# A change to a kernel

A Trainium2 kernel in Tile. Each change is traced through the code before it is run; then its result is given, and at the end why.

## The inputs

From the reference program:

~~~python
D_MODEL = 1024
BATCH = 1
SEQ = 256
DEPTH = 1
N_MIXERS = 4
NORM_EPS = 1e-6
NEG_INF = -1e30
F32 = jnp.float32
MOBA_HEADS = 16
MOBA_HEAD_DIM = D_MODEL // MOBA_HEADS
MOBA_BLOCK = 256
MOBA_TOPK = 3
MOBA_Q_CHUNK = 16
RWKV_HEAD_DIM = 64
RWKV_HEADS = D_MODEL // RWKV_HEAD_DIM
RWKV_DECAY_LORA = 64
RWKV_AAA_LORA = 64
RWKV_GATE_LORA = 160
RWKV_GN_EPS = 64e-5
RWKV_N_MIX = 6
SSD_D_INNER = 2 * D_MODEL
SSD_HEAD_DIM = 64
SSD_HEADS = SSD_D_INNER // SSD_HEAD_DIM
SSD_GROUPS = 4
SSD_STATE = 128
SSD_CONV = 4
SSD_CHUNK = 128
SSD_CONV_DIM = SSD_D_INNER + 2 * SSD_GROUPS * SSD_STATE
SSD_IN_DIM = SSD_D_INNER + SSD_CONV_DIM + SSD_HEADS
SSD_NORM_EPS = 1e-5
CONF_KERNEL = 31
CONF_LN_EPS = 1e-5
D_FF = 2816
FFN_CONV = 3
HEAD_DIM = 64
N_SB_HEADS = 8
N_FOX_HEADS = 8
SB_WIDTH = N_SB_HEADS * HEAD_DIM
FOX_WIDTH = N_FOX_HEADS * HEAD_DIM
MIX_WIDTH = SB_WIDTH + FOX_WIDTH
IN_WIDTH = 3 * SB_WIDTH + 3 * FOX_WIDTH + N_FOX_HEADS
BLOCK_Q = 128
N_MOD = 9
EPS = 1e-6
def setup_inputs(seed=0):
    out = dict(first_inputs(seed))
    for name, value in second_inputs(seed + 1).items():
        if name != "x":
            out[name + "_2"] = value
    return out
def setup_inputs(seed=0):
    import zlib
    import numpy as np
    out = dict(_drawn_inputs(seed))
    spreads = {}
    factors = {'norm_mix': 6.647,
     'norm_ffn': 3.605,
     'ffn_conv_b': 6.878,
     'b_mod_2': 3.667,
     'g_ffn1_2': 6.365,
     'g_mix_2': 4.587,
     'g_q_2': 8.0,
     'g_k_2': 8.0,
     'g_ffn2_2': 7.975}
    for name, (base, spread) in spreads.items():
        noise = np.random.default_rng([zlib.crc32(name.encode()), seed]).standard_normal(out[name].shape)
        drawn = base * np.exp(spread * noise) if base else spread * noise
        out[name] = jnp.asarray(drawn.astype(out[name].dtype))
    for name, factor in factors.items():
        out[name] = (out[name] * factor).astype(out[name].dtype)
    return out
~~~

## The kernel

This version passes the check below. Parts that the changes do not touch are left out, as marked.

~~~python
from contextlib import ExitStack
import numpy as np
import concourse.bass as bass
import concourse.tile as tile
from concourse import mybir
from concourse.masks import make_identity
from concourse._compat import with_exitstack
F32 = mybir.dt.float32
# ... lines 9 to 14 stand in the diff
KT = D // P
NJ = 2816 // P
NPAIR = 8
PC = 1024
# ... lines 19 to 43 stand in the diff
for _n, _w in (("nm", 8), ("nf", 8), ("nfin", 8), ("g1", 8), ("gm", 8), ("g2", 8), ("bmod", 72),
               ("gq", 4), ("gk", 4), ("cw0", 44), ("cw1", 44), ("cw2", 44), ("cb", 44), ("bf", 1)):
    VEC[_n] = (_off, _w)
    _off += _w
NVEC = _off
@with_exitstack
def block_kernel(ctx: ExitStack, tc: tile.TileContext, xT, vec, crep, wstream, wf, wmod, out):
    nc = tc.nc
    act, dve, pool, pe = nc.scalar, nc.vector, nc.gpsimd, nc.tensor
    const = ctx.enter_context(tc.tile_pool(name="const", bufs=1))
    work = ctx.enter_context(tc.tile_pool(name="work", bufs=2))
    wpool = ctx.enter_context(tc.tile_pool(name="wpool", bufs=3))
    psum = ctx.enter_context(tc.tile_pool(name="psum", bufs=4, space=bass.MemoryType.PSUM))
    uid = [0]
    def nm(s):
        uid[0] += 1
# ... lines 60 to 71 stand in the diff
        pe.matmul(o, lhsT, rhs, start=start, stop=stop, skip_group_check=True)
    def mm3(o, sh, sl, mh, ml, start=False, stop=False):
        mm(o, sh, mh, start=start)
# ... lines 75 to 125 stand in the diff
        return const.tile([P, 1536], dt, tag=tag, name=nm(tag), bufs=1)
    vh, vl = [None, None], [None, None]
    def v_alloc():
        for i in range(2):
            for lst, tag in ((vh, "va" if i == 0 else "vb"), (vl, "vc" if i == 0 else "vd")):
                lst[i] = big(tag, F32R).rearrange("p (t a f) -> p t a f", t=2, a=4)
                pool.memset(f32(lst[i][:, :, :, 64:128]), 0.0)
    ident = const.tile([P, P], F32, tag="ident", name="ident")
    make_identity(nc, ident)
    identr = const.tile([P, P], F32R, tag="identr", name="identr")
    dve.tensor_copy(identr, ident)
    ones = const.tile([P, P], F32, tag="ones", name="ones")
# ... lines 138 to 142 left out
    for o in (0, 256):
        pool.affine_select(out=cmask[:, o : o + P], in_=cmask[:, o : o + P], compare_op=ALU.is_ge,
                           fill=BIG, base=0, pattern=[[-1, P]], channel_multiplier=1)
    tmp = wt(384)
    pool.memset(tmp, 0.0)
    for o in (0, 256):
        pool.affine_select(out=tmp[:, o : o + P], in_=tmp[:, o : o + P], compare_op=ALU.is_gt,
                           fill=-BIG, base=0, pattern=[[1, P]], channel_multiplier=-1)
    smask = const.tile([P, 384], F32R, tag="smask", name="smask")
# ... lines 152 to 154 left out
    pool.affine_select(out=tmp2[:, 0:P], in_=tmp2[:, 0:P], compare_op=ALU.is_ge,
                       fill=0.0, base=0, pattern=[[-1, P]], channel_multiplier=1)
    ntri = const.tile([P, 256], F32R, tag="ntri", name="ntri")
    dve.tensor_copy(ntri, tmp2)
    ctri = const.tile([P, 256], F32, tag="ctri", name="ctri")
    pool.memset(ctri, 1.0)
    pool.affine_select(out=ctri[:, 0:P], in_=ctri[:, 0:P], compare_op=ALU.is_ge,
                       fill=0.0, base=0, pattern=[[1, P]], channel_multiplier=-1)
    hsel = const.tile([P, 2], F32, tag="hsel", name="hsel")
    pool.memset(hsel, 1.0)
    pool.affine_select(out=hsel[:, 0:1], in_=hsel[:, 0:1], compare_op=ALU.is_ge,
# ... lines 166 to 194 stand in the diff
            mstate["loaded"] += 1
    def mod_steps(k):
        for _ in range(k):
            i = mstate["done"]
            if i >= 72:
                return
            mod_load(i + 3)
            dve.scalar_tensor_tensor(out=raw[("m", i)], in0=raw[("m", i)], scalar=1.0, in1=cst["c"],
                                     op0=ALU.mult, op1=ALU.mult, accum_out=modacc[:, i : i + 1])
            mstate["done"] += 1
    gm = {}
    def mod_vectors(s, gname):
        o = 24 * s
        dve.tensor_tensor(out=mod[:, o : o + 16], in0=modacc[:, o : o + 16],
                          in1=vcol("bmod", o, 16), op=ALU.add)
        a = const.tile([P, 8], F32, tag=f"ga{s}", name=f"ga{s}")
        dve.scalar_tensor_tensor(out=a, in0=mod[:, o + 8 : o + 16], scalar=1.0, in1=vcol(gname, 0, 8),
                                 op0=ALU.add, op1=ALU.mult)
        gm[s] = (a, mod[:, o : o + 8])
    def mod_gate(s, f):
        o = 24 * s + 16
        dve.tensor_tensor(out=mod[:, o : o + 8], in0=modacc[:, o : o + 8],
                          in1=vcol("bmod", o, 8), op=ALU.add)
        g = const.tile([P, 8], F32, tag=f"gate{s}", name=f"gate{s}")
        dve.tensor_scalar(g, mod[:, o : o + 8], 1.0, f, op0=ALU.add, op1=ALU.mult)
        return g
    def sumsq(b, col, k, scale=1.0):
        sq = wt(T)
        act.activation(sq, x[:, k], AF.Square, scale=scale)
        for i in range(2):
            mm(b[:, col + i : col + i + 1], sq[:, i * P : (i + 1) * P], ones[:, 0:1],
# ... lines 226 to 243 stand in the diff
            dve.scalar_tensor_tensor(out=t, in0=x[:, k], scalar=g[:, k : k + 1], in1=row,
                                     op0=ALU.mult, op1=ALU.mult)
            if shift is None:
                act.copy(hh[:, k], t)
                dve.tensor_tensor(out=hl[:, k], in0=t, in1=f32(hh[:, k]), op=ALU.subtract)
            else:
# ... lines 250 to 267 stand in the diff
            o = acc[m // 2][:, (m % 2) * T : (m % 2) * T + T]
            c = slice(m * P, (m + 1) * P)
            mm3(o, wh[:, c], wl[:, c], ah, al, start=(first and m % 2 == 0), stop=last)
    def two_tiles(b, pa, pb):
        ws = (weights(pa), weights(pb))
        for k in range(KT):
            c = slice(k * P, (k + 1) * P)
# ... lines 275 to 286 stand in the diff
                for s in range(2):
                    act.activation(cc[:, s], b[:, s * T : (s + 1) * T], AF.Identity,
                                   bias=vcol("cb", s * NJ + j), scale=vcol("cw2", s * NJ + j))
                for s in range(2):
                    for tap in (1, 2):
                        dve.scalar_tensor_tensor(
                            out=cc[:, s, tap:], in0=b[:, s * T : (s + 1) * T - tap],
                            scalar=vcol(f"cw{2 - tap}", s * NJ + j), in1=cc[:, s, tap:],
                            op0=ALU.mult, op1=ALU.add)
                act.activation(sg, cc[:, 0], AF.Silu)
                dve.tensor_tensor(out=a, in0=sg, in1=cc[:, 1], op=ALU.mult)
            else:
                act.activation(sg, b[:, 0:T], AF.Silu)
                dve.tensor_tensor(out=a, in0=b[:, T : 2 * T], in1=sg, op=ALU.mult)
            act.copy(ah, a)
            dve.tensor_tensor(out=al, in0=a, in1=f32(ah), op=ALU.subtract)
            per_unit(j)
            if pend is not None:
# ... lines 305 to 312 stand in the diff
            wh, wl = weights((w, "v", 4 * c + i))
            for kk in range(2):
                k = 2 * i + kk
                r = slice(kk * 512, (kk + 1) * 512)
                for t in range(2):
                    o = bs[t]
                    tk = slice(t * P, (t + 1) * P)
                    mm(o, hh[:, k, tk], wh[:, r], start=(k == 0))
                    mm(o, hh[:, k, tk], wl[:, r])
                    mm(o, hl[:, k, tk], wh[:, r], stop=(k == KT - 1))
        for t in range(2):
            src = bs[t].rearrange("p (a s f) -> p a s f", a=4, s=2)
            for s in range(2):
                oh = vh[c][:, t, :, s * 128 : s * 128 + 64]
                ol = vl[c][:, t, :, s * 128 : s * 128 + 64]
                act.copy(oh, src[:, :, s])
                dve.tensor_tensor(out=ol, in0=src[:, :, s], in1=f32(oh), op=ALU.subtract)
    def qk_tiles(w, p):
        b = bank()
# ... lines 332 to 339 stand in the diff
        act.copy(qh[:, 1], b[:, T : 2 * T])
        dve.scalar_tensor_tensor(out=ql[:, 0], in0=b[:, 0:T], scalar=scale, in1=f32(qh[:, 0]),
                                 op0=ALU.mult, op1=ALU.subtract)
        dve.tensor_tensor(out=ql[:, 1], in0=b[:, T : 2 * T], in1=f32(qh[:, 1]), op=ALU.subtract)
        return qh, ql
    def qk_normed(b, fp, gq, gk):
        sq, qk = wt(), wt()
        act.activation(sq, b, AF.Square)
        act.copy(qk, b)
        s = bank()
        for c in range(4):
            mm(s[:, 2 * c : 2 * c + 2], sq[:, c * P : (c + 1) * P], hsel, start=(c == 0), stop=True)
        u = work.tile([P, 8], F32, tag="hu", name=nm("hu"))
        dve.tensor_scalar(u, s[:, 0:8], 1.0 / 64, EPS, op0=ALU.mult, op1=ALU.add)
        r = work.tile([P, 8], F32, tag="hr", name=nm("hr"))
        pool.tensor_tensor(out=r, in0=u, in1=mhalf, op=ALU.pow)
        re = wt().rearrange("p (c f) -> p c f", c=8)
# ... lines 357 to 364 stand in the diff
                                     op0=ALU.mult, op1=ALU.mult)
        qh, ql = qk_tile_pair()
        act.copy(qh.rearrange("p a b -> p (a b)"), qk)
        dve.tensor_tensor(out=ql.rearrange("p a b -> p (a b)"), in0=qk,
                          in1=f32(qh.rearrange("p a b -> p (a b)")), op=ALU.subtract)
# ... lines 370 to 386 stand in the diff
            mm(b[:, P:384], fk, ftr[:, 0:T], stop=True)
        sm = wt(384)
        mn = work.tile([P, 2], F32, tag="mn", name=nm("mn"), bufs=4)
        for t, (o, n) in enumerate(((0, P), (P, T))):
            dve.tensor_tensor_reduce(sm[:, o : o + n], b[:, o : o + n], cmask[:, o : o + n], 1.0, 3.0e38,
                                     ALU.add, ALU.min, mn[:, t : t + 1])
        if fq is not None:
            mz = work.tile([P, 2], F32, tag="mz", name=nm("mz"), bufs=4)
            pool.tensor_tensor(out=mz, in0=mn, in1=fq, op=ALU.subtract)
            mn = work.tile([P, 2], F32, tag="mn2", name=nm("mn2"), bufs=4)
            pool.tensor_tensor(out=mn, in0=mz, in1=fq, op=ALU.add)
        pr = wt(384)
        sums = work.tile([P, 2], F32, tag="sums", name=nm("sums"), bufs=4)
        for t, (o, n) in enumerate(((0, P), (P, T))):
            act.activation(pr[:, o : o + n], sm[:, o : o + n], AF.Exp, bias=mn[:, t : t + 1], scale=-1.0,
                           accum_out=sums[:, t : t + 1])
        rs = work.tile([P, 2], F32, tag="rs", name=nm("rs"), bufs=4)
        dve.reciprocal(rs, sums)
        for t, (o, n) in enumerate(((0, P), (P, T))):
# ... lines 406 to 412 stand in the diff
        return split384(b[:, 0:384])
    def split384(src):
        ph, pl = rt(), rt()
# ... lines 416 to 444 stand in the diff
    def attend(pts, pair):
        c, a = pair // 4, pair % 4
# ... lines 447 to 477 stand in the diff
        act.copy(wfh, wfs)
        dve.tensor_tensor(out=wfl, in0=wfs, in1=f32(wfh), op=ALU.subtract)
        b = bank()
        for k in range(KT):
            mm3(b[0:8, 0:T], wfh[:, k], wfl[:, k], hh[:, k], hl[:, k], start=(k == 0), stop=(k == KT - 1))
        y = work.tile([8, T], F32, tag="fy", name="fy", bufs=1)
        e = work.tile([8, T], F32, tag="fe", name="fe", bufs=1)
        bf = vcol("bf")[0:8]
        act.activation(e, b[0:8, 0:T], AF.Abs, bias=bf)
        dve.tensor_scalar(y, b[0:8, 0:T], bf, 0.0, op0=ALU.add, op1=ALU.min)
        act.activation(e, e, AF.Exp, scale=-1.0)
        act.activation(e, e, AF.Ln, bias=1.0)
# ... lines 490 to 496 left out
        mm(f[:, 0:8], ctri[:, 0:P], lf40[:, 0, 0:8], start=True, stop=True)
        mm(f[:, 8:16], ctri[:, P:T], lf40[:, 0, 0:8])
        mm(f[:, 8:16], ctri[:, 0:P], lf40[:, 1, 0:8], stop=True)
        fq = work.tile([P, 2, 8], F32, tag="fq", name="fq", bufs=1)
        dve.tensor_copy(fq.rearrange("p i h -> p (i h)"), f[:, 0:16])
        g = bank()
        mm(g[0:40, 0:T], lf40[:, 0], ctri, start=True)
        mm(g[0:40, P:T], lf40[:, 1], ctri[:, 0:P], stop=True)
        th = work.tile([40, T], F32R, tag="fth", name="fth", bufs=1)
        act.copy(th, g[0:40, 0:T])
# ... lines 507 to 592 stand in the diff
    return w[:, c0 : c0 + P].reshape(KT, P, P).transpose(1, 0, 2).reshape(P, PC)
def layout(inputs):
    g = {k: np.asarray(v) for k, v in inputs.items()}
    xT = np.ascontiguousarray(g["x"][0].T.reshape(KT, P, T).transpose(1, 0, 2))
    cw = g["ffn_conv_w"][0]
    bf = np.zeros((P, 1), np.float32)
    bf[0:8, 0] = g["b_f_2"][0]
    vec = np.concatenate(
# ... lines 601 to 603 left out
        axis=1)
# ... lines 605 to 615 left out
    def piece(pc):
        w, kind, i = pc
        if w == "a":
            if kind == "v":
                return vpiece(wqkv, 2 * D + 512 * (i // 4), i % 4)
            if kind == "o":
                return wo[i * P : (i + 1) * P]
            return _cols(wqkv, (0 if kind == "q" else D) + i * P)
        if w == "b":
            if kind == "v":
                return vpiece(win, 1024 + 1536 * (i // 4), i % 4)
            h = SB_FOX[i]
            if kind == "o":
                return wo2[h * P : (h + 1) * P]
            base = (0 if kind == "q" else 512) + (h * P if h < 4 else 1536 + (h - 4) * P)
            return _cols(win, base)
        gate, up, down = ff[w]
        if kind == "d":
# ... lines 634 to 644 stand in the diff
def kernel(**inputs):
    import concourse.bacc as _bacc
    import concourse.tile as _tile
    from concourse import mybir as _mybir
    from concourse.bass_utils import run_bass_kernel_spmd as _run
    nc = _bacc.Bacc("TRN2", target_bir_lowering=False, num_devices=1)
    arrays, args = {}, []
    for name, a in layout(inputs).items():
        arrays[f"in_{name}_dram"] = a
        args.append(nc.dram_tensor(f"in_{name}_dram", a.shape, _mybir.dt.from_np(a.dtype), kind="ExternalInput").ap())
    args.append(nc.dram_tensor("out_0_dram", (P, KT, T), _mybir.dt.float32, kind="ExternalOutput").ap())
# ... lines 656 to 660 left out
~~~

## The check

Each version is built for the chip and then run in the instruction-level simulator with its race detector on. The run must end, and the outputs must be finite and agree with the reference within bounds. A version can fail by a data race, a semaphore race, a deadlock, NaN or inf, wrong values, a read of memory that it has not written, or a refusal by the build. The simulator fills memory that was never written with NaN and refuses most reads of bytes that still belong to an earlier tile. Tile gives a tile its slot at its first write; tiles of one tag take their slots in the order in which the code first writes them, while other ready work may be reordered; a deadlock over slots is found when the kernel is built. The race detector takes semaphore waits and drains, with what follows from them, as order. Queue order serves between TensorE's matmuls and transposes, except in the row-tile case below; on another engine it does not order a compute instruction's write after an earlier compute instruction's read, whatever the distance. It also counts as data races, when nothing orders them, two engines on one PSUM bank and 32-partition quadrant, reads included; two matmuls from different row tiles of one tiling mode into one bank and quadrant; and two Pool instructions in which different Q7 cores both read or both write the same 16 partitions, the cores being counted from each operand's start partition. A wait on an engine's compute instruction covers its earlier compute instructions. Most reads of SBUF or PSUM bytes last written under another tensor's name are refused, padding included.

## Change 1, to the kernel above

~~~diff
--- before.py
+++ after.py
@@ -9,6 +9,7 @@
 F32R = mybir.dt.float32r
 AF = mybir.ActivationFunctionType
 ALU = mybir.AluOpType
+AX = mybir.AxisListType
 P = 128
 T = 256
 D = 1024
@@ -19,25 +20,25 @@
 EPS = 1e-6
 BIG = float(2.0**100)
 def _stream():
-    groups = []
+    s = []
     for w in ("a", "b"):
-        groups.append([(w, "q", 0), (w, "k", 0)])
-        groups.append([(w, "v", i) for i in range(2)])
-        groups.append([(w, "v", i) for i in range(2, 4)])
-        for p in range(1, NPAIR):
-            groups.append([(w, "q", p), (w, "k", p)] + ([(w, "o", p - 2)] if p > 1 else []))
-            if p == (3 if w == "a" else 2):
-                groups.append([(w, "v", i) for i in range(4, 6)])
-                groups.append([(w, "v", i) for i in range(6, 8)])
-        groups.append([(w, "o", NPAIR - 2), (w, "o", NPAIR - 1)])
+        qk = [[(w, "q", p), (w, "k", p)] for p in range(NPAIR)]
+        s += qk[0] + qk[1] + [(w, "v", i) for i in range(4)]
+        for p in range(2, NPAIR):
+            s += qk[p]
+            if p == V1_AT[w] + 2:
+                s += [(w, "v", i) for i in range(4, 8)]
+        s += [(w, "o", p) for p in range(NPAIR)]
         for f in ("0", "1") if w == "a" else ("2",):
-            groups.append([(f, "g", 0), (f, "u", 0)])
+            s += [(f, "g", 0), (f, "u", 0)]
             for j in range(1, NJ):
-                groups.append([(f, "g", j), (f, "u", j), (f, "d", j - 1)])
-            groups.append([(f, "d", NJ - 1)])
-    return groups
-GROUPS = _stream()
-NPIECES = sum(len(g) for g in GROUPS)
+                s += [(f, "g", j), (f, "u", j), (f, "d", j - 1)]
+            s.append((f, "d", NJ - 1))
+    return s
+V1_AT = {"a": 2, "b": 0}
+PIECES = _stream()
+NPIECES = len(PIECES)
+PER_LOAD = 2
 SB_FOX = [0, 4, 1, 5, 2, 6, 3, 7]
 VEC = {}
 _off = 0
@@ -60,12 +61,14 @@
         return f"{s}_{uid[0]}"
     def bank():
         return psum.tile([P, 512], F32, tag="rot", name=nm("rot"), bufs=4)
+    def acc_bank(i):
+        return psum.tile([P, 512], F32, tag=f"acc{i}", name=nm("acc"), bufs=1)
     def accs():
-        return [psum.tile([P, 512], F32, tag=f"acc{i}", name=nm("acc"), bufs=1) for i in range(4)]
+        return [acc_bank(i) for i in range(4)]
     def wt(n=512):
-        return work.tile([P, 512], F32, tag="w", name=nm("w"), bufs=10)[:, 0:n]
+        return work.tile([P, 512], F32, tag="w", name=nm("w"), bufs=8)[:, 0:n]
     def rt(n=384):
-        return work.tile([P, 384], F32R, tag="r", name=nm("r"), bufs=14)[:, 0:n]
+        return work.tile([P, 384], F32R, tag="r", name=nm("r"), bufs=12)[:, 0:n]
     def f32(ap):
         return ap.bitcast(F32)
     def mm(o, lhsT, rhs, start=False, stop=False):
@@ -75,51 +78,42 @@
         mm(o, sh, ml)
         mm(o, sl, mh, stop=stop)
     x = const.tile([P, KT, T], F32, tag="x", name="x")
-    act.dma_start(x[:, 0:4], xT[:, 0:4])
-    act.dma_start(x[:, 4:8], xT[:, 4:8])
+    for i in range(4):
+        act.dma_start(x[:, 2 * i : 2 * i + 2], xT[:, 2 * i : 2 * i + 2])
     vecs = const.tile([P, NVEC], F32, tag="vecs", name="vecs")
     act.dma_start(vecs, vec)
     def vcol(name, i=0, n=1):
         o = VEC[name][0] + i
         return vecs[:, o : o + n]
-    pieces = [pc for g in GROUPS for pc in g]
-    group_of, first_of = {}, []
-    n = 0
-    for gi, g in enumerate(GROUPS):
-        first_of.append(n)
-        for pc in g:
-            group_of[pc] = gi
-            n += 1
-    index_of = {pc: i for i, pc in enumerate(pieces)}
+    index_of = {pc: i for i, pc in enumerate(PIECES)}
     raw, hi, lo = {}, {}, {}
-    LOAD_AHEAD, SPLIT_AHEAD = 2, 5
+    LOAD_AHEAD, SPLIT_AHEAD = 6, 4
     state = {"loaded": 0, "split": 0}
-    def load_to(g):
-        while state["loaded"] <= min(g, len(GROUPS) - 1):
-            gi = state["loaded"]
-            k = len(GROUPS[gi])
-            t = wpool.tile([P, 3 * PC], F32, tag="w32", name=nm("w32"), bufs=3)
-            s = first_of[gi] * PC
-            nc.sync.dma_start(t[:, : k * PC], wstream[:, s : s + k * PC])
-            for i, pc in enumerate(GROUPS[gi]):
-                raw[pc] = t[:, i * PC : (i + 1) * PC]
-            state["loaded"] += 1
+    def load_to(i):
+        while state["loaded"] <= min(i, NPIECES - 1):
+            n = state["loaded"]
+            k = min(PER_LOAD, NPIECES - n)
+            t = wpool.tile([P, PER_LOAD * PC], F32, tag="w32", name=nm("w32"), bufs=4)
+            nc.sync.dma_start(t[:, : k * PC], wstream[:, n * PC : (n + k) * PC])
+            for i_ in range(k):
+                raw[PIECES[n + i_]] = t[:, i_ * PC : (i_ + 1) * PC]
+            state["loaded"] += k
     def split_to(i):
         while state["split"] <= min(i, NPIECES - 1):
-            pc = pieces[state["split"]]
-            load_to(group_of[pc])
-            h = wpool.tile([P, PC], F32R, tag="wh", name=nm("wh"), bufs=7)
-            l = wpool.tile([P, PC], F32R, tag="wl", name=nm("wl"), bufs=7)
+            pc = PIECES[state["split"]]
+            load_to(state["split"])
+            h = wpool.tile([P, PC], F32R, tag="wh", name=nm("wh"), bufs=6)
+            l = wpool.tile([P, PC], F32R, tag="wl", name=nm("wl"), bufs=6)
             act.copy(h, raw[pc])
             dve.tensor_tensor(out=l, in0=raw[pc], in1=f32(h), op=ALU.subtract)
             hi[pc], lo[pc] = h, l
             state["split"] += 1
     def weights(pc):
         i = index_of[pc]
-        load_to(group_of[pc] + LOAD_AHEAD)
+        load_to(i + LOAD_AHEAD)
         split_to(i + SPLIT_AHEAD)
         return hi[pc], lo[pc]
-    load_to(1)
+    load_to(3)
     wfs = const.tile([P, KT, 8], F32, tag="wfs", name="wfs")
     act.dma_start(wfs, wf)
     def big(tag, dt):
@@ -166,29 +160,31 @@
                        fill=0.0, base=63, pattern=[[0, 1]], channel_multiplier=-1)
     pool.affine_select(out=hsel[:, 1:2], in_=hsel[:, 1:2], compare_op=ALU.is_ge,
                        fill=0.0, base=-64, pattern=[[0, 1]], channel_multiplier=1)
-    fself = big("va", F32)[:, 0:1024].rearrange("p (h q) -> p h q", h=8)
-    pool.memset(fself, 0.0)
+    fsel = const.tile([P, 8], F32R, tag="fsel", name="fsel")
+    tmp3 = wt(8)
+    pool.memset(tmp3, 0.0)
     for b in (0, -32):
-        pool.affine_select(out=fself, in_=fself, compare_op=ALU.not_equal, fill=1.0, base=b,
-                           pattern=[[-1, 8], [0, P]], channel_multiplier=1)
-    fsel = const.tile([P, 8, P], F32R, tag="fsel", name="fsel")
-    dve.tensor_copy(fsel, fself)
+        pool.affine_select(out=tmp3, in_=tmp3, compare_op=ALU.not_equal, fill=1.0, base=b,
+                           pattern=[[-1, 8]], channel_multiplier=1)
+    dve.tensor_copy(fsel, tmp3)
     ftr = const.tile([P, T], F32R, tag="ftr", name="ftr")
     pool.memset(f32(ftr), 0.0)
     lf40 = const.tile([P, 2, 40], F32, tag="lf40", name="lf40")
     pool.memset(lf40, 0.0)
     hh = const.tile([P, KT, T], F32R, tag="hh", name="hh")
     hl = const.tile([P, KT, T], F32R, tag="hl", name="hl")
+    osto = const.tile([P, 2, NPAIR, T], F32R, tag="osto", name="osto")
     modacc = const.tile([P, 72], F32, tag="modacc", name="modacc")
     mod = const.tile([P, 72], F32, tag="mod", name="mod")
     cst = {}
     mstate = {"loaded": 0, "done": 0}
-    def mod_start():
+    def mod_start(limit):
+        mstate["limit"] = limit
         cst["c"] = big("vd", F32)[:, 0:D]
         act.dma_start(cst["c"], crep)
         act.activation(cst["c"], cst["c"], AF.Silu)
     def mod_load(to):
-        while mstate["loaded"] < min(to, 72):
+        while mstate["loaded"] < min(to, mstate["limit"]):
             i = mstate["loaded"]
             raw[("m", i)] = big(("va", "vb", "vc")[i % 3], F32)[:, 0:D]
             nc.sync.dma_start(raw[("m", i)], wmod[:, i])
@@ -226,18 +222,26 @@
                start=(k == 0 and i == 0 and col == 0), stop=(k == KT - 1))
     def spread(rs):
         dg = wt(T).rearrange("p (i q) -> p i q", i=2)
-        for i in range(2):
-            dve.tensor_scalar(dg[:, i], ident, rs[:, i : i + 1], None, op0=ALU.mult)
         r = bank()
         for i in range(2):
-            mm(r[:, i * P : (i + 1) * P], ones, dg[:, i], start=(i == 0), stop=True)
-        return r[:, 0:T]
+            dve.tensor_scalar(dg[:, i], ones, rs[:, i : i + 1], None, op0=ALU.mult)
+            pe.transpose(r[:, i * P : (i + 1) * P], dg[:, i], ident)
+        row = work.tile([P, T], F32, tag="row", name=nm("row"))
+        act.copy(row, r[:, 0:T])
+        return row
     def rstd(s):
         u = work.tile([P, 2], F32, tag="nu", name=nm("nu"))
         dve.tensor_scalar(u, s, 1.0 / D, EPS, op0=ALU.mult, op1=ALU.add)
         r = work.tile([P, 2], F32, tag="nr", name=nm("nr"))
         pool.tensor_tensor(out=r, in0=u, in1=mhalf[:, 0:2], op=ALU.pow)
         return r
+    def raw_tiles(g):
+        for k in range(KT):
+            raw_tile(k, g)
+    def raw_tile(k, g):
+        act.activation(hh[:, k], x[:, k], AF.Copy, scale=g[:, k : k + 1])
+        dve.scalar_tensor_tensor(out=hl[:, k], in0=x[:, k], scalar=g[:, k : k + 1], in1=f32(hh[:, k]),
+                                 op0=ALU.mult, op1=ALU.subtract)
     def apply_norm(row, g, shift):
         for k in range(KT):
             t = wt(T)
@@ -250,18 +254,61 @@
                 act.activation(hh[:, k], t, AF.Identity, bias=shift[:, k : k + 1])
                 dve.scalar_tensor_tensor(out=hl[:, k], in0=t, scalar=shift[:, k : k + 1],
                                          in1=f32(hh[:, k]), op0=ALU.add, op1=ALU.subtract)
-    def norm(g, shift=None):
+    def shift_pair(shift):
+        if shift is None:
+            return None
+        sp = const.tile([P, KT, 2], F32R, tag="shp", name=nm("shp"))
+        act.copy(sp[:, :, 0], shift)
+        dve.tensor_tensor(out=sp[:, :, 1], in0=shift, in1=f32(sp[:, :, 0]), op=ALU.subtract)
+        return sp
+    def shift_product(sp, pa, pb):
+        if sp is None:
+            return None
         b = bank()
-        for k in range(KT):
-            sumsq(b, 0, k)
-        apply_norm(spread(rstd(b[:, 0:2])), g, shift)
-    def add_to_x(acc, m, gate):
-        a = acc[m // 2][:, (m % 2) * T : (m % 2) * T + T]
-        if gate is None:
-            dve.tensor_tensor(out=x[:, m], in0=a, in1=x[:, m], op=ALU.add)
-        else:
-            dve.scalar_tensor_tensor(out=x[:, m], in0=a, scalar=gate[:, m : m + 1], in1=x[:, m],
-                                     op0=ALU.mult, op1=ALU.add)
+        for s, pc in enumerate((pa, pb)):
+            wh, wl = weights(pc)
+            o = b[:, 2 * s : 2 * s + 2]
+            for k in range(KT):
+                c = slice(k * P, (k + 1) * P)
+                mm(o, wh[:, c], sp[:, k], start=(s == 0 and k == 0))
+                mm(o, wl[:, c], sp[:, k], stop=(k == KT - 1))
+        cs = work.tile([P, 2], F32, tag="cs", name=nm("cs"))
+        dve.tensor_reduce(cs, b[:, 0:4].rearrange("p (s c) -> p s c", s=2), axis=AX.X, op=ALU.add)
+        return cs
+    def late_norm(b, row, cs):
+        u = wt()
+        for s in range(2):
+            dve.tensor_tensor(out=u[:, s * T : (s + 1) * T], in0=b[:, s * T : (s + 1) * T], in1=row, op=ALU.mult)
+        if cs is not None:
+            for s in range(2):
+                dve.tensor_scalar(u[:, s * T : (s + 1) * T], u[:, s * T : (s + 1) * T], cs[:, s : s + 1], None,
+                                  op0=ALU.add)
+        return u
+    def begin(g, shift, units, row_fn=None):
+        sp = shift_pair(shift)
+        cs = [shift_product(sp, *u) for u in units]
+        if row_fn is None:
+            b = bank()
+            for k in range(KT):
+                sumsq(b, 0, k)
+            row_fn = lambda: spread(rstd(b[:, 0:2]))
+        bs = [bank(), bank()]
+        two_tiles(bs[0], *units[0])
+        row = row_fn()
+        two_tiles(bs[1], *units[1])
+        apply_norm(row, g, shift)
+        return [late_norm(b, row, c) for b, c in zip(bs, cs)]
+    def add_to_x(acc, gate, then=None):
+        for m in range(KT):
+            a = acc[m // 2][:, (m % 2) * T : (m % 2) * T + T]
+            if gate is None:
+                dve.tensor_tensor(out=x[:, m], in0=a, in1=x[:, m], op=ALU.add)
+            else:
+                dve.scalar_tensor_tensor(out=x[:, m], in0=a, scalar=gate[:, m : m + 1], in1=x[:, m],
+                                         op0=ALU.mult, op1=ALU.add)
+            if m % 2 and then is not None:
+                then(m - 1)
+                then(m)
     def proj_back(acc, pc, ah, al, first, last):
         wh, wl = weights(pc)
         for m in range(KT):
@@ -275,12 +322,16 @@
             for s in range(2):
                 mm3(b[:, s * T : (s + 1) * T], ws[s][0][:, c], ws[s][1][:, c], hh[:, k], hl[:, k],
                     start=(k == 0 and s == 0), stop=(k == KT - 1))
-    def ffn(f, gate_fn, per_unit):
+    def ffn(f, g, shift, per_unit, row_fn=None):
+        us = begin(g, shift, [((f, "g", j), (f, "u", j)) for j in range(2)], row_fn)
         acc = accs()
         pend = None
         for j in range(NJ):
-            b = bank()
-            two_tiles(b, (f, "g", j), (f, "u", j))
+            if j < 2:
+                b = us[j]
+            else:
+                b = bank()
+                two_tiles(b, (f, "g", j), (f, "u", j))
             a, sg, ah, al = wt(T), wt(T), rt(T), rt(T)
             if f == "0":
                 cc = wt().rearrange("p (s t) -> p s t", s=2)
@@ -305,8 +356,7 @@
                 proj_back(acc, (f, "d", j - 1), *pend, first=(j == 1), last=False)
             pend = (ah, al)
         proj_back(acc, (f, "d", NJ - 1), *pend, first=False, last=True)
-        gate = gate_fn()
-        return acc, gate
+        return acc
     def v_chunk(w, c):
         bs = [bank(), bank()]
         for i in range(4):
@@ -332,8 +382,8 @@
         two_tiles(b, (w, "q", p), (w, "k", p))
         return b
     def qk_tile_pair():
-        return (work.tile([P, 2, T], F32R, tag="qkh", name=nm("qkh"), bufs=2),
-                work.tile([P, 2, T], F32R, tag="qkl", name=nm("qkl"), bufs=2))
+        return (work.tile([P, 2, T], F32R, tag="qkh", name=nm("qkh"), bufs=3),
+                work.tile([P, 2, T], F32R, tag="qkl", name=nm("qkl"), bufs=3))
     def qk_plain(b, scale):
         qh, ql = qk_tile_pair()
         act.activation(qh[:, 0], b[:, 0:T], AF.Copy, scale=scale)
@@ -357,8 +407,7 @@
         dve.tensor_copy(re, r.unsqueeze(2).to_broadcast([P, 8, 64]))
         rb = bank()
         for c in range(4):
-            mm(rb[:, c * P : (c + 1) * P], re[:, 2 * c : 2 * c + 2].rearrange("p a b -> p (a b)"), ident,
-               start=(c == 0), stop=True)
+            pe.transpose(rb[:, c * P : (c + 1) * P], re[:, 2 * c : 2 * c + 2].rearrange("p a b -> p (a b)"), ident)
         for i, g in ((0, gq), (1, gk)):
             dve.scalar_tensor_tensor(out=qk[:, i * T : (i + 1) * T], in0=qk[:, i * T : (i + 1) * T],
                                      scalar=g[:, fp : fp + 1], in1=rb[:, i * T : (i + 1) * T],
@@ -370,17 +419,22 @@
         return qh, ql
     def rows(s):
         return slice(64 * s, 64 * s + 64)
-    def softmax_scores(qk, s):
+    att = {"n": 0, "late": False}
+    def att_bank():
+        if att["late"]:
+            return bank()
+        att["n"] += 1
+        return acc_bank(att["n"] % 4)
+    def softmax_scores(qk):
         qh, ql = qk
-        b = bank()
-        r = rows(s)
+        bs = [att_bank(), att_bank()]
         for t, (o, n) in enumerate(((0, P), (P, T))):
             tk = slice(t * P, (t + 1) * P)
-            out_ = b[:, o : o + n]
-            mm(out_, qh[r, 0, tk], qh[r, 1, 0:n], start=(t == 0))
-            mm(out_, qh[r, 0, tk], ql[r, 1, 0:n])
-            mm(out_, ql[r, 0, tk], qh[r, 1, 0:n], stop=True)
-        return b
+            for i, (sq, sk) in enumerate(((qh, qh), (qh, ql), (ql, qh))):
+                for s in range(2):
+                    r = rows(s)
+                    mm(bs[s][:, o : o + n], sq[r, 0, tk], sk[r, 1, 0:n], start=(t == 0 and i == 0), stop=(i == 2))
+        return bs
     def softmax_probs(b, fq=None, fk=None):
         if fk is not None:
             mm(b[:, 0:P], fk, ftr[:, 0:P])
@@ -406,7 +460,7 @@
             dve.tensor_scalar(pr[:, o : o + n], pr[:, o : o + n], rs[:, t : t + 1], None, op0=ALU.mult)
         return pr
     def probs_transposed(pr):
-        b = bank()
+        b = att_bank()
         pe.transpose(b[:, 0:P], pr[:, 0:P], ident)
         pe.transpose(b[:, P : 2 * P], pr[:, P : 2 * P], ident)
         pe.transpose(b[:, 2 * P : 3 * P], pr[:, 2 * P : 3 * P], ident)
@@ -416,29 +470,29 @@
         act.copy(ph, src)
         dve.tensor_tensor(out=pl, in0=src, in1=f32(ph), op=ALU.subtract)
         return ph, pl
-    def stick_weights(qk, s):
+    def stick_scores(qk):
         qh, ql = qk
-        b = bank()
-        r = rows(s)
+        bs = [att_bank(), att_bank()]
         for t, (o, n, q0) in enumerate(((0, T, 0), (T, P, P))):
             tk = slice(t * P, (t + 1) * P)
-            out_ = b[:, o : o + n]
-            mm(out_, qh[r, 1, tk], qh[r, 0, q0:T], start=(t == 0))
-            mm(out_, qh[r, 1, tk], ql[r, 0, q0:T])
-            mm(out_, ql[r, 1, tk], qh[r, 0, q0:T])
-        mm(b[:, 0:384], identr, smask)
-        az = wt(384)
-        act.activation(az, b[:, 0:384], AF.Abs)
-        act.activation(az, az, AF.Exp, scale=-1.0)
-        act.activation(az, az, AF.Ln, bias=1.0)
-        sp = wt(384)
-        dve.scalar_tensor_tensor(out=sp, in0=b[:, 0:384], scalar=0.0, in1=az, op0=ALU.max, op1=ALU.add)
-        sh, sl = rt(), rt()
-        act.copy(sh, sp)
-        dve.tensor_tensor(out=sl, in0=sp, in1=f32(sh), op=ALU.subtract)
-        for v in (sh, sl):
-            mm(b[:, 0:384], ntri[:, 0:P], v)
-            mm(b[:, P : 2 * P], ntri[:, P : 2 * P], v[:, T:384], stop=(v is sl))
+            for i, (sk, sq) in enumerate(((qh, qh), (qh, ql), (ql, qh))):
+                for s in range(2):
+                    r = rows(s)
+                    mm(bs[s][:, o : o + n], sk[r, 1, tk], sq[r, 0, q0:T], start=(t == 0 and i == 0))
+        out_ = []
+        for b in bs:
+            mm(b[:, 0:384], identr, smask)
+            az = wt(384)
+            act.activation(az, b[:, 0:384], AF.Abs)
+            act.activation(az, az, AF.Exp, scale=-1.0)
+            act.activation(az, az, AF.Ln, bias=1.0)
+            dve.scalar_tensor_tensor(out=az, in0=b[:, 0:384], scalar=0.0, in1=az, op0=ALU.max, op1=ALU.add)
+            out_.append((b, split384(az)))
+        return out_
+    def stick_weights(b, v):
+        for u in v:
+            mm(b[:, 0:384], ntri[:, 0:P], u)
+            mm(b[:, P : 2 * P], ntri[:, P : 2 * P], u[:, T:384], stop=(u is v[1]))
         w = wt(384)
         act.activation(w, b[:, 0:384], AF.Exp)
         return split384(w)
@@ -447,31 +501,50 @@
         b = bank()
         for s, (ph, pl) in enumerate(pts):
             cs = slice(64 * s, 64 * s + 128)
-            mm3v(b[:, 0:T], vh[c][:, 0, a, cs], vl[c][:, 0, a, cs], ph[:, 0:T], pl[:, 0:T], start=(s == 0))
-            mm3v(b[:, P:T], vh[c][:, 1, a, cs], vl[c][:, 1, a, cs], ph[:, T:384], pl[:, T:384], stop=(s == 1))
-        oh, ol = rt(T), rt(T)
+            mm3(b[:, 0:T], vh[c][:, 0, a, cs], vl[c][:, 0, a, cs], ph[:, 0:T], pl[:, 0:T], start=(s == 0))
+            mm3(b[:, P:T], vh[c][:, 1, a, cs], vl[c][:, 1, a, cs], ph[:, T:384], pl[:, T:384], stop=(s == 1))
+        oh, ol = osto[:, 0, pair], osto[:, 1, pair]
         act.copy(oh, b[:, 0:T])
         dve.tensor_tensor(out=ol, in0=b[:, 0:T], in1=f32(oh), op=ALU.subtract)
         return oh, ol
-    mm3v = mm3
-    def moba():
-        acc = accs()
+    def attention(w, g, shift, order, qk_fn, score_fn, prob_fn, extra):
+        att["late"] = False
+        us = begin(g, shift, [((w, "q", p), (w, "k", p)) for p in range(2)])
+        qk = {p: qk_fn(p, us[p]) for p in range(2)}
+        v_chunk(w, 0)
+        extra()
         pend = None
-        qk = qk_plain(qk_tiles("a", 0), -0.125)
-        v_chunk("a", 0)
         for p in range(NPAIR):
-            sc = [softmax_scores(qk, s) for s in range(2)]
-            pr = [softmax_probs(b) for b in sc]
-            if p + 1 < NPAIR:
-                qk = qk_plain(qk_tiles("a", p + 1), -0.125)
-            pts = [probs_transposed(t) for t in pr]
+            if p == 6:
+                att["late"] = True
+                acc = accs()
+            sc = score_fn(p, qk.pop(p))
             if pend is not None:
-                proj_back(acc, ("a", "o", p - 1), *pend, first=(p == 1), last=False)
-            if p == 2:
-                v_chunk("a", 1)
-            pend = attend(pts, p)
-        proj_back(acc, ("a", "o", NPAIR - 1), *pend, first=False, last=True)
+                attend(pend, order[p - 1])
+            if p + 2 < NPAIR:
+                b = bank()
+                two_tiles(b, (w, "q", p + 2), (w, "k", p + 2))
+                qk[p + 2] = qk_fn(p + 2, b)
+            else:
+                for i in range(2):
+                    o = 2 * (p - 6) + i
+                    proj_back(acc, (w, "o", o), osto[:, 0, order[o]], osto[:, 1, order[o]], first=(o == 0), last=False)
+            if p == V1_AT[w]:
+                v_chunk(w, 1)
+            pend = prob_fn(p, sc)
+        for o in (4, 5):
+            proj_back(acc, (w, "o", o), osto[:, 0, order[o]], osto[:, 1, order[o]], first=False, last=False)
+        attend(pend, order[7])
+        for o in (6, 7):
+            proj_back(acc, (w, "o", o), osto[:, 0, order[o]], osto[:, 1, order[o]], first=False, last=(o == 7))
         return acc
+    def moba(g):
+        return attention(
+            "a", g, None, list(range(NPAIR)),
+            lambda p, b: qk_plain(b, -0.125),
+            lambda p, qk: [softmax_probs(b) for b in softmax_scores(qk)],
+            lambda p, pr: [probs_transposed(t) for t in pr],
+            lambda: None)
     def forget_prefix():
         wfh = work.tile([P, KT, 8], F32R, tag="wfh", name="wfh", bufs=1)
         wfl = work.tile([P, KT, 8], F32R, tag="wfl", name="wfl", bufs=1)
@@ -507,86 +580,75 @@
         act.copy(ftr[0:8], g[0:8, 0:T])
         dve.tensor_tensor(out=ftr[32:40], in0=g[32:40, 0:T], in1=f32(th[32:40]), op=ALU.subtract)
         return fq
-    def mixer():
-        acc = accs()
+    def mixer(g, shift):
         gq = const.tile([P, 4], F32, tag="gqs", name="gqs")
         dve.tensor_scalar(gq, vcol("gq", 0, 4), -0.125, None, op0=ALU.mult)
         gk = vcol("gk", 0, 4)
-        def qk_of(p):
-            b = qk_tiles("b", p)
+        fq = []
+        def qk_fn(p, b):
             h = SB_FOX[p]
             return qk_plain(b, 0.125) if h < 4 else qk_normed(b, h - 4, gq, gk)
-        pend = None
-        qk = qk_of(0)
-        v_chunk("b", 0)
-        fq = forget_prefix()
-        for p in range(NPAIR):
+        def score_fn(p, qk):
             h = SB_FOX[p]
-            if h >= 4:
-                sc = [softmax_scores(qk, s) for s in range(2)]
-                pr = [softmax_probs(sc[s], fq[:, :, 2 * (h - 4) + s], fsel[:, 2 * (h - 4) + s]) for s in range(2)]
-            else:
-                pts = [stick_weights(qk, s) for s in range(2)]
-            if p + 1 < NPAIR:
-                qk = qk_of(p + 1)
-            if h >= 4:
-                pts = [probs_transposed(t) for t in pr]
-            if pend is not None:
-                proj_back(acc, ("b", "o", p - 1), *pend, first=(p == 1), last=False)
-            if p == 1:
-                v_chunk("b", 1)
-            pend = attend(pts, h)
-        proj_back(acc, ("b", "o", NPAIR - 1), *pend, first=False, last=True)
-        return acc
-    norm(vcol("nm", 0, 8))
+            if h < 4:
+                return stick_scores(qk)
+            bs = softmax_scores(qk)
+            hs = [2 * (h - 4) + s for s in range(2)]
+            return [softmax_probs(bs[s], fq[0][:, :, hs[s]], fsel[:, hs[s] : hs[s] + 1].to_broadcast([P, P]))
+                    for s in range(2)]
+        def prob_fn(p, sc):
+            if SB_FOX[p] < 4:
+                return [stick_weights(*t) for t in sc]
+            return [probs_transposed(t) for t in sc]
+        return attention("b", g, shift, SB_FOX, qk_fn, score_fn, prob_fn, lambda: fq.append(forget_prefix()))
+    raw_tiles(vcol("nm", 0, 8))
     v_alloc()
-    acc = moba()
-    for m in range(KT):
-        add_to_x(acc, m, None)
-    norm(vcol("nf", 0, 8))
-    mod_start()
+    acc = moba(vcol("nm", 0, 8))
+    add_to_x(acc, None, lambda m: raw_tile(m, vcol("nf", 0, 8)))
+    mod_start(64)
+    def steps(j0, j1, total):
+        n = j1 - j0 + 1
+        return lambda j: mod_steps((j - j0 + 1) * total // n - (j - j0) * total // n) if j0 <= j <= j1 else None
+    acc = ffn("0", vcol("nf", 0, 8), None, steps(2, 18, 16))
+    mod_vectors(0, "g1")
     gfg = const.tile([P, 8], F32, tag="gfg", name="gfg")
-    acc, _ = ffn("0", lambda: None, lambda j: mod_steps(1 if j < 16 else 2))
-    mod_vectors(0, "g1")
     dve.tensor_tensor(out=gfg, in0=gm[0][0], in1=vcol("nfin", 0, 8), op=ALU.mult)
-    for m in range(KT):
-        add_to_x(acc, m, None)
-    b = bank()
+    add_to_x(acc, None, lambda m: raw_tile(m, gfg))
+    rows12 = []
+    def joint_rows():
+        b = rows12[0]
+        r1 = rstd(b[:, 0:2])
+        u2 = work.tile([P, 2], F32, tag="u2", name="u2", bufs=1)
+        dve.tensor_tensor(out=u2, in0=r1, in1=r1, op=ALU.mult)
+        dve.tensor_tensor(out=u2, in0=b[:, 2:4], in1=u2, op=ALU.mult)
+        r2 = rstd(u2)
+        r12 = work.tile([P, 2], F32, tag="r12", name="r12", bufs=1)
+        dve.tensor_tensor(out=r12, in0=r2, in1=r1, op=ALU.mult)
+        rows12.append(spread(r1))
+        return spread(r12)
+    rows12.append(bank())
     for k in range(KT):
-        sumsq(b, 0, k)
-        sumsq(b, 2, k, scale=vcol("nfin", k))
-    r1 = rstd(b[:, 0:2])
-    u2 = work.tile([P, 2], F32, tag="u2", name="u2", bufs=1)
-    s2 = work.tile([P, 2], F32, tag="s2", name="s2", bufs=1)
-    dve.tensor_copy(s2, b[:, 2:4])
-    dve.tensor_tensor(out=u2, in0=r1, in1=r1, op=ALU.mult)
-    dve.tensor_tensor(out=u2, in0=u2, in1=s2, op=ALU.mult)
-    r2 = rstd(u2)
-    r12 = work.tile([P, 2], F32, tag="r12", name="r12", bufs=1)
-    dve.tensor_tensor(out=r12, in0=r2, in1=r1, op=ALU.mult)
-    row1 = spread(r1)
-    row12 = spread(r12)
-    apply_norm(row12, gfg, gm[0][1])
-    for k in range(KT):
-        dve.scalar_tensor_tensor(out=x[:, k], in0=x[:, k], scalar=vcol("nfin", k), in1=row1,
-                                 op0=ALU.mult, op1=ALU.mult)
-    acc, gate = ffn("1", lambda: mod_gate(0, 0.5), lambda j: mod_steps(2 if j % 2 else 3))
+        sumsq(rows12[0], 0, k)
+        sumsq(rows12[0], 2, k, scale=vcol("nfin", k))
+    def finish_first_block(j):
+        if j == 1:
+            for k in range(KT):
+                dve.scalar_tensor_tensor(out=x[:, k], in0=x[:, k], scalar=vcol("nfin", k), in1=rows12[1],
+                                         op0=ALU.mult, op1=ALU.mult)
+        steps(2, 21, 48)(j)
+    acc = ffn("1", gfg, gm[0][1], finish_first_block, joint_rows)
+    gate = mod_gate(0, 0.5)
     mod_vectors(1, "gm")
-    for m in range(KT):
-        add_to_x(acc, m, gate)
-    norm(*gm[1])
+    add_to_x(acc, gate, lambda m: raw_tile(m, gm[1][0]))
     v_alloc()
-    acc = mixer()
+    acc = mixer(*gm[1])
     gate = mod_gate(1, 1.0)
     mod_vectors(2, "g2")
-    for m in range(KT):
-        add_to_x(acc, m, gate)
-    norm(*gm[2])
-    acc, gate = ffn("2", lambda: mod_gate(2, 0.5), lambda j: None)
-    for m in range(KT):
-        add_to_x(acc, m, gate)
-        if m % 2:
-            nc.sync.dma_start(out[:, m - 1 : m + 1], x[:, m - 1 : m + 1])
+    add_to_x(acc, gate, lambda m: raw_tile(m, gm[2][0]))
+    mod_start(72)
+    acc = ffn("2", *gm[2], steps(3, 18, 8))
+    gate = mod_gate(2, 0.5)
+    add_to_x(acc, gate, lambda m: nc.sync.dma_start(out[:, m - 1 : m + 1], x[:, m - 1 : m + 1]) if m % 2 else None)
 def _feat(v):
     return np.ascontiguousarray(v.reshape(-1, P).T)
 def _cols(w, c0):
@@ -634,11 +696,8 @@
             return down[i * P : (i + 1) * P]
         return _cols(gate if kind == "g" else up, i * P)
     ws = np.empty((P, NPIECES * PC), np.float32)
-    n = 0
-    for grp in GROUPS:
-        for pc in grp:
-            ws[:, n * PC : (n + 1) * PC] = piece(pc)
-            n += 1
+    for n, pc in enumerate(PIECES):
+        ws[:, n * PC : (n + 1) * PC] = piece(pc)
     wf = np.ascontiguousarray(win[:, 3072:3080].reshape(KT, P, 8).transpose(1, 0, 2))
     wmod = np.ascontiguousarray(g["w_mod_2"][0].T.reshape(72, P, D).transpose(1, 0, 2))
     return {"xT": xT, "vec": np.ascontiguousarray(vec), "crep": crep, "wstream": ws, "wf": wf, "wmod": wmod}
~~~

### Trace

1. Hunks in order.
 - `_stream`: the piece order becomes q0 k0 q1 k1 v0-3, then q/k 2..7 with v4-7 inserted, then o0-7. Loads are pairs of pieces.
 - Pools: `w` 10→8, `r` 14→12, `w32` 3×12 KiB→4×8 KiB, `wh`/`wl` 7→6, `qkh`/`qkl` 2→3. New: `osto` 16 KiB, `row`, `shp`, `cs`. `fsel` shrinks to [P,8].
 - `spread` and `qk_normed` use PE transposes.
 - `raw_tile`, `shift_product`, `late_norm` and `begin` apply the norm after the first two projections.
 - Attention scores go to `acc` banks until p = 6. Output projections come at the end.
 - `mod_start(limit)` runs twice. `joint_rows` is new.

2. Does the piece order match use? `begin` asks for q0,k0,q1,k1 and `v_chunk(w,0)` asks for v0-3. For "a", trip p=2 runs tiles q4,k4 and then `v_chunk(w, 1)`; the stream puts v4-7 after p==4. For "b" both stand at q2,k2, since V1_AT is 0. Then o0,o1 at p=6, o2,o3 at p=7, then 4..7. The ffn loop takes g0 u0 g1 u1 d0 g2 u2 d1, as streamed. Piece counts are 32 per attention and 2+63+1=66 per ffn, all even, so loads pair cleanly.

3. Does any piece lose its slot too early? With a shift, `shift_product` calls `weights` on k1 (index i+3), giving `split_to(i+7)`: eight splits i..i+7 over six `wh` slots, while `two_tiles(bs[0], *units[0])` still reads i and i+1. So splits i+6 and i+7 must wait for that later read. Is this a cycle? The read needs hh, hl, a bank and splits i, i+1; none of those needs split i+6. The next `weights(pc)` for i..i+3 creates no further split. Both shift products need only i..i+3, which are already held. ACT's Square work for `sumsq` follows those blocked copies in code, but it uses another tag and is ready, so it may be scheduled ahead of them. Slots i and i+1 then come free: no cycle.

4. Raw loads: at `weights(i)` the load reaches i+6 while splits have reached i+3. At most pieces i+4..i+7 wait unsplit, two tiles of four. In the shift case the reach is i+9, with pieces i+6..i+9 pending, also two tiles.

5. PSUM slots in `begin`: shift banks u0,u1, the sumsq bank and bs[0] fill four `rot` slots. The spread bank and bs[1] take slots released by the `cs` reduce or by `rstd`. For ffn "1" the order is rows12[0], u0, u1, bs[0], two spread banks, then bs[1]; the spread banks take u0/u1 slots after `tensor_reduce`. Nothing in that chain looks back.

6. Shift product flags: start only at s==0,k==0; columns 2:4 find cleared bits and overwrite, as the Trainium skill's PSUM page describes for groups on disjoint columns. Columns hold W·hi and W·lo; the reduce over X sums them to [P,2]. Three `shp` lifetimes share one slot, one at a time. Two `cs` tiles are live with two slots.

7. Norm arithmetic: hh holds g·x, so the projection times row plus W·shift equals the projection of the normed input. `spread`: dg[j,i]=rs[j]; its transpose is rs[token] on every partition, the required row. Then `apply_norm` rewrites hh after both raw projections, so v, q2.. and the forget gate read normed data. In ffn "1", row12 scales x·gfg, and x itself is multiplied by nfin·row1 only at j==1, after `begin`'s last read. `rows12[1]` and row12 occupy the two `row` slots. r1 and r2 occupy the two `nr` slots.

8. Row tiles: scores alternate rows 0-63 and 64-127, but `bs[s][:, o : o + n]` sends each to its own bank. Bank numbers in the mixer: p=0 acc1,acc2; p=1 acc3,acc0, then transposes acc1,acc2. acc1 is reused only after `stick_weights` has read it, through the slot release. Each bank starts at t==0,i==0. Later K=128 matmuls into the bank are of another tiling mode.

9. At p==6 `accs()` comes after late mode is set. Its first writes follow p=5's scores and transposes on those tags, and the scores go to `rot`. Needed at p=6: two score banks, one attend bank, then transposes as score banks release. Stick at p=6 holds two while attend uses a third. `first=(o == 0)` is met first in code.

10. Is `osto` written before its reads? `attend(pend, order[p - 1])` at p=6 has filled order 0..5; o0..o5 read within that, and order[6] is attended at p=7. order[7] is attended before o6,o7. The weight rows use the same SB_FOX order.

11. Slots: `qkh` live p, p+1, p+2: three. `r` at most 4+4+4=12 for stick, with pend releasing earlier. `w`: two late-norm tiles plus short-lived ones, eight slots.

12. Space: −4−3−4−8−4=−23 KiB (less about 32 bytes for the new `fsel`), against 16+2+4=22 KiB and some small tags. The total falls slightly.

13. Mod vectors: 16 steps, then 48, reach the limit 64; `mod_vectors(2)` needs up to 63. The last 8 fill 64..71 before `mod_gate(2)`. The telescoping quotients total 16, 48 and 8. Loads stop at 64, so `v_alloc` may reuse va-vd; `mod_start(72)` rewrites vd.

14. Operands: `AF.Copy` with a per-partition scale is a [P,1] pointer scale, which the ScalarE page allows. `fsel[...].to_broadcast([P, P])` gives a stationary column step of 0, within the step range that the TensorE page gives for Fast Weight Load. `tmp3` is memset before its selects. `tensor_reduce` and the tensor_tensor forms each take one PSUM input.

15. Weighing: no wrong order, bank clash, unwritten read or growth was found. The riskiest access is the second read of q0,k0 past eight splits; it closes because `two_tiles(bs[0], *units[0])` depends on nothing behind split i+6. Some doubt is left for the builder's view of that wait and of the step-0 weights. The forecast is a pass.

Verdict before the run: it passes the check (chance of passing: 77 in 100).

### Result

The version passed the check.

## Why change 1 passed

A near version deadlocked:

~~~text
DeadlockException: Deadlock detected!
Tile vb_1022_6701 (needed by I-6702, InstMemset from kernel.py::126) is waiting for a slot of tag 'vb' of pool 'const' (bufs=1); all of that tag's slots are held by vb_1013_6603.
Tile vd_1349_8543 (needed by I-8544, InstDMACopy from kernel.py::183) is waiting for a slot of tag 'vd' of pool 'const' (bufs=1); all of that tag's slots are held by vd_1023_6703.
Tile vc_1021_6699 (needed by I-6700, InstMemset from kernel.py::126) is waiting for a slot of tag 'vc' of pool 'const' (bufs=1); all of that tag's slots are held by vc_1014_6606.
[cut]
~~~

From that version to this one:

~~~diff
--- before.py
+++ after.py
@@ -179,10 +179,11 @@
     cst = {}
     mstate = {"loaded": 0, "done": 0}
-    def mod_start():
+    def mod_start(limit):
+        mstate["limit"] = limit
         cst["c"] = big("vd", F32)[:, 0:D]
         act.dma_start(cst["c"], crep)
         act.activation(cst["c"], cst["c"], AF.Silu)
     def mod_load(to):
-        while mstate["loaded"] < min(to, 72):
+        while mstate["loaded"] < min(to, mstate["limit"]):
             i = mstate["loaded"]
             raw[("m", i)] = big(("va", "vb", "vc")[i % 3], F32)[:, 0:D]
@@ -605,5 +606,5 @@
     acc = moba(vcol("nm", 0, 8))
     add_to_x(acc, None, lambda m: raw_tile(m, vcol("nf", 0, 8)))
-    mod_start()
+    mod_start(64)
     def steps(j0, j1, total):
         n = j1 - j0 + 1
@@ -645,5 +646,5 @@
     mod_vectors(2, "g2")
     add_to_x(acc, gate, lambda m: raw_tile(m, gm[2][0]))
-    mod_start()
+    mod_start(72)
     acc = ffn("2", *gm[2], steps(3, 18, 8))
     gate = mod_gate(2, 0.5)
~~~

The easiest place to break is the reuse of `va`, `vb`, `vc` and `vd` (one slot each) by both the modulation loads and `v_alloc`. Ffn "0" and "1" complete 16 + 48 = 64 steps. At step 63, `mod_load(i + 3)` asks for 66. With `min(to, 72)`, the near version also loads columns 64 and 65, into `vb` (64 % 3 = 1) and `vc` (65 % 3 = 2). Their only readers are steps in ffn "2", after the mixer.

The message fits. The memsets of `vc_1021` and `vb_1022` wait on `vc_1014` and `vb_1013`, likely those two columns. Their readers also take the new `cst["c"]`, likely `vd_1349`, whose DMA waits for `vd_1023`. That is likely `v_alloc`'s fourth tile, freed only after the mixer, which itself needs `vb` and `vc`. The cycle closes.

`mod_start(64)` with `min(to, mstate["limit"])` stops loading at column 63, whose step releases its slot. `mod_start(72)` opens 64 to 71 after the mixer's code. The rule comes from the message: a single-slot tag's slot must be released before its next tile. The original kernel asked for 28 + 55 steps, so all 72 were consumed before the second `v_alloc`.

On a chip. No chip run of this version is shown, and a pass in the simulator leaves that open.

The trace in hindsight. Step 13 decided it: 16 + 48 + 8 recounts to 72, and "Loads stop at 64, so v_alloc may reuse va-vd" is the line that the near version lacks. The step does not spell out the cycle through `vd`, and step 15 names step 3's eight splits over six slots as the riskiest access, whereas the near version's run shows the `vb`/`vc` prefetch was the place that broke. The pass settles step 15's doubt about the builder's view of that wait. Steps 2, 8 and 12 recount as written: 32 and 66 pieces, 24 `att_bank` calls in the first attention so the mixer starts at acc1, and −23 against 22 KiB. Step 13 rested on no left-out lines.

To carry over. When a prefetching loop is split into phases and other tiles take the same single-slot tags in between, count loads as well as steps at the phase end: a tile loaded ahead whose reader comes after the other user can close a slot cycle.
